# A change to a kernel

A Trainium2 kernel in Tile for eight cores. Each change is traced through the code before it is run; then its result is given, and at the end why.

## The inputs

From the reference program:

~~~python
D_MODEL = 1024
BATCH = 1
SEQ = 1024
DEPTH = 1
N_BRANCH = 4
BW = 256
EPS = 1e-6
RWKV_HEADS = 4
RWKV_HEAD = BW // RWKV_HEADS
RWKV_DECAY_LORA = 64
RWKV_A_LORA = 64
RWKV_SHIFT_WIDTH = 3 * BW + RWKV_DECAY_LORA + RWKV_A_LORA
RWKV_LN_EPS = 64e-5
HGRN_HEADS = 4
HGRN_EXPAND = BW // HGRN_HEADS
HGRN_VHEAD = BW // HGRN_HEADS
HGRN_CHUNK = 64
RET_HEADS = 4
RET_VHEAD = BW // RET_HEADS
RET_QKHEAD = RET_VHEAD // 2
RET_QK = RET_HEADS * RET_QKHEAD
RET_CHUNK = 128
ROPE_BASE = 10000.0
LRU_BLOCKS = 4
LRU_BLOCK = BW // LRU_BLOCKS
CONV_WIDTH = 4
LRU_C = 8.0
IN_SPLITS = (
    BW, BW, BW, RWKV_DECAY_LORA, RWKV_A_LORA, BW,
    BW, BW, BW, BW,
    RET_QK, RET_QK, BW, BW,
    BW, BW,
    N_BRANCH * D_MODEL,
)
IN_WIDTH = sum(IN_SPLITS)
kernel_name = "hybrid_rwkv7_hgrn2_retnet_rglru_trunk"
~~~

The reference program's inputs, by name, type and shape, before any split over the cores:

~~~text
x: bfloat16 [1, 1024, 1024]
c: bfloat16 [1, 1024]
norm_g: bfloat16 [1, 1024]
w_mod: bfloat16 [1, 1024, 3072]
b_mod: bfloat16 [1, 3072]
w_in: bfloat16 [1, 1024, 7552]
rwkv_mu: bfloat16 [1, 896]
rwkv_w0: bfloat16 [1, 256]
rwkv_w2: bfloat16 [1, 64, 256]
rwkv_a0: bfloat16 [1, 256]
rwkv_a2: bfloat16 [1, 64, 256]
rwkv_kk: bfloat16 [1, 256]
rwkv_ka: bfloat16 [1, 256]
rwkv_rk: bfloat16 [1, 256]
rwkv_ln_g: bfloat16 [1, 256]
rwkv_ln_b: bfloat16 [1, 256]
hgrn_lb: bfloat16 [1, 256]
hgrn_norm_g: bfloat16 [1, 256]
ret_norm_g: bfloat16 [1, 256]
lru_conv_w: bfloat16 [1, 4, 256]
lru_conv_b: bfloat16 [1, 256]
lru_wa: bfloat16 [1, 4, 64, 64]
lru_ba: bfloat16 [1, 256]
lru_wx: bfloat16 [1, 4, 64, 64]
lru_bx: bfloat16 [1, 256]
lru_lam: bfloat16 [1, 256]
w_branch: bfloat16 [1, 4, 256, 1024]
w_out: bfloat16 [1, 1024, 1024]
final_g: bfloat16 [1024]
~~~

## The kernel

This version passes the check below. Parts that the changes do not touch are left out, as marked.

~~~python
import ml_dtypes
import numpy as np
import concourse.bass as bass
from concourse import mybir
BF = mybir.dt.bfloat16
F32 = mybir.dt.float32
U16 = mybir.dt.uint16
AF = mybir.ActivationFunctionType
OP = mybir.AluOpType
ds = bass.ds
HALO = 4
W = 128 + HALO
LEVELS = (64, 32, 16, 8, 4, 2, 1)
def input_shard_spec():
    return {
        "x": (None, ("core_a", "core_b", "hbm"), None),
        "w_mod": (None, None, ("core_a", "core_b", "hbm")),
        "b_mod": (None, ("core_a", "core_b", "hbm")),
    }
class _Pack:
    def __init__(self):
        self.parts, self.at, self.n = [], {}, 0
    def add(self, name, arr):
        arr = np.asarray(arr, dtype=np.float64).reshape(128, -1)
        self.at[name] = (self.n, self.n + arr.shape[1])
        self.parts.append(arr)
        self.n += arr.shape[1]
    def array(self):
        return np.concatenate(self.parts, axis=1)
def _tables():
    i = np.arange(128)
    row, col = i[:, None], i[None, :]
    cb = _Pack()
    for m in LEVELS[:-1][::-1]:
        same = row // (2 * m) == col // (2 * m)
        cb.add("inv%d" % m, same & (col % (2 * m) >= m) & (row % (2 * m) < m))
    hm = np.zeros((128, 7, 64))
    for li, m in enumerate(LEVELS):
        c = np.arange(64)
        blk = c // m
        hm[:, li, :] = (row // (2 * m) == blk[None, :]) & (row % (2 * m) < m)
    cb.add("hmask", hm)
    cb.add("causal", row <= col)
    cb.add("bones", row // 64 == col // 64)
    cb.add("bmean", (row // 64 == col // 64) / 64.0)
    cb.add("ind2", row // 64 == np.arange(2)[None, :])
    cb.add("hd4", row // 32 == np.arange(4)[None, :])
    cb.add("id64", row % 64 == np.arange(64)[None, :])
    rot = np.zeros((128, 128))
    for o in range(128):
        d = o % 32
        if d < 16:
            rot[o + 16, o] = -1.0
        else:
            rot[o - 16, o] = 1.0
    cb.add("rot", rot)
    cu = _Pack()
    lt, le = row < col, row <= col
# ... lines 59 to 64 left out
    lg = np.log1p(-np.exp2(-5.0 - h)).astype(np.float64)
    lgp = lg[i // 32]
    inv = (1.0 / (10000.0 ** np.linspace(0.0, 1.0, 16, dtype=np.float32))).astype(np.float32)
    pc = np.zeros((8, 128, 4 * 128 + 2))
    for c in range(8):
        pos = (np.arange(128) + 128 * c).astype(np.float32)
        ang = (inv[(i % 32) % 16][:, None] * pos[None, :]).astype(np.float64)
        gq = np.exp(lgp[:, None] * (i[None, :] + 1.0))
        gk = np.exp(-lgp[:, None] * (i[None, :] + 1.0)) * 32.0 ** -0.5
        pc[c, :, 0:128] = np.cos(ang) * gq
        pc[c, :, 128:256] = np.cos(ang) * gk
        pc[c, :, 256:384] = np.sin(ang) * gq
        pc[c, :, 384:512] = np.sin(ang) * gk
        pc[c, :, 512] = 1.0 if c == 0 else 0.0
    gC = np.exp(lgp * 128.0).astype(np.float32)[:, None]
    return cb, cu, pc, gC
def kernel(tc, ins, outs):
    nc = tc.nc
    V, A, G, T = nc.vector, nc.scalar, nc.gpsimd, nc.tensor
    out = outs[0]
    cb, cu, pc, gC = _tables()
    id_d = nc.inline_tensor(np.eye(128).astype(ml_dtypes.bfloat16), name="idtab")
    cb_d = nc.inline_tensor(cb.array().astype(ml_dtypes.bfloat16), name="cbtab")
    cu_d = nc.inline_tensor(cu.array().astype(np.uint16), name="cutab")
    pc_d = nc.inline_tensor(pc.astype(ml_dtypes.bfloat16), name="pctab")
    gc_d = nc.inline_tensor(gC, name="gctab")
    from contextlib import ExitStack
    with ExitStack() as es:
        sb = es.enter_context(tc.sbuf_pool(name="sb", bufs=1))
        wk = es.enter_context(tc.sbuf_pool(name="wk", bufs=1))
        ps = es.enter_context(tc.psum_pool(name="ps", bufs=1))
        def S(shape, dt, name, tag=None):
            return sb.tile(shape, dt, name=name, tag=tag or name)
        def P2(name):
            return ps.tile([128, 512], F32, name=name, tag="mm", bufs=2)
        def PG(name):
            return ps.tile([128, 512], F32, name=name, tag="g", bufs=6)
        pid_sp = nc.sync.partition_id()
        pid_v = nc.vector.partition_id()
        c_sb = S([128, 8], BF, "c_sb")
        nc.sync.dma_start(c_sb[:], ins["c"][0].rearrange("(p k) -> p k", k=8))
        xo = S([128, 1024], BF, "xo")
        nc.sync.dma_start(xo[:], ins["x"][0])
        wmod = S([128, 8, 384], BF, "wmod", tag="gA")
        nc.sync.dma_start(wmod[:], ins["w_mod"][0].rearrange("(p k) n -> p k n", k=8))
        identt = S([128, 128], BF, "identt")
        nc.scalar.dma_start(identt[:], id_d[:])
        ident = identt[:]
        bm = S([1, 384], BF, "bm")
        nc.scalar.dma_start(bm[:], ins["b_mod"][:, :])
        ngr = S([8, 128], BF, "ngr")
        nc.scalar.dma_start(ngr[:], ins["norm_g"][0].rearrange("(r c) -> r c", c=128))
        win = ins["w_in"][0].rearrange("(k p) n -> p k n", p=128)
        ws = []
        off0 = pid_sp + ((pid_sp + 1) // 8) * 4
        off1 = pid_sp + 9 + (pid_sp + 6) // 8 + ((pid_sp + 5) // 8) * 4 + ((pid_sp + 3) // 8) * 4
        off2 = pid_sp + 7 + ((pid_sp + 6) // 8) * 6 + ((pid_sp + 4) // 8) * 4 + ((pid_sp + 2) // 8) * 3
        offs = (off0, off1, off2)
        def load_ws(q):
            w = S([128, 8, 128], BF, "ws%d" % q)
            ws.append(w)
            return nc.sync.dma_start(w[:], win[:, :, ds(nc.sync.snap(offs[q] * 128), 128)])
        load_ws(0)
        PR = S([37, 128], BF, "PR")
        at = {}
        r = 0
        for key, n in (("rwkv_mu", 7), ("rwkv_w0", 2), ("rwkv_a0", 2), ("rwkv_kk", 2), ("rwkv_ka", 2), ("rwkv_rk", 2),
                       ("lru_lam", 2), ("lru_conv_w", 8), ("lru_conv_b", 2), ("lru_ba", 2), ("lru_bx", 2),
                       ("hgrn_norm_g", 2), ("ret_norm_g", 2)):
            src = ins[key][0]
            src = src.flatten().rearrange("(r c) -> r c", c=128)
            nc.sync.dma_start(PR[r:r + n, :], src)
            at[key] = r
            r += n
        lora = S([128, 256], BF, "lora")
        nc.sync.dma_start(lora[0:64, :], ins["rwkv_w2"][0])
        nc.sync.dma_start(lora[64:128, :], ins["rwkv_a2"][0])
        load_ws(1)
        load_ws(2)
        CB = S([128, cb.n], BF, "CB")
        nc.sync.dma_start(CB[:], cb_d[:])
        CU = S([128, cu.n], U16, "CU")
        nc.sync.dma_start(CU[:], cu_d[:])
        def cbs(name):
            a, b = cb.at[name]
            return CB[:, a:b]
        xg = S([128, 2, 8, 4, 128], BF, "xg", tag="gH")
        modr = S([128, 8, 3], F32, "modr")
        dst = [S([128, 8, W], BF, "dst%d" % s) for s in range(3)]
        mgd = S([128, 8, 512], BF, "mgd")
        SRx = S([128, 8, 128], F32, "SRx")
        SR = SRx[:].bitcast(BF)
        SHx = S([128, 8, 102], F32, "SHx")
        SH = SHx[:].bitcast(BF)
        dram = es.enter_context(tc.tile_pool(name="dr", bufs=1, space=bass.MemoryType.DRAM))
        fin = dram.tile([8, 128, 1024], BF, name="fin")
        cc = es.enter_context(tc.collective(
            replica_groups=[list(range(8))],
            shared_outs=[xg[:], modr[:], dst[0][:], dst[1][:], dst[2][:], mgd[:], SRx[:], SHx[:], fin[:]], sems=10))
        def gather(i, o, src):
            inc = cc.remote_dma_broadcast_einops(o[:], src[:], remote_sem=cc.sems[i], repeat="R p f -> S p R f")
            cc.wait_inc(cc.sems[i], 16, acquire=[o[:]])
        def a2a(i, o, src):
            cc.remote_dma_broadcast_einops(o[:], src[:], remote_sem=cc.sems[i], rearrange="R p S f -> S p R f")
            cc.wait_inc(cc.sems[i], 16, acquire=[o[:]])
        mh = S([128, 8], F32, "mh")
        G.memset(mh[:], -0.5)
        zeros = S([128, 512], BF, "zeros")
        def zero_ps(t, n):
            T.matmul(t[:, 0:n], lhsT=zeros[:, 0:128], rhs=zeros[:, 0:n], start=True, stop=True, skip_group_check=True)
        def mm(o, l, r_, start=True, stop=True):
            T.matmul(o, lhsT=l, rhs=r_, start=start, stop=stop, skip_group_check=True)
        ALL = {mybir.EngineType.PE, mybir.EngineType.DVE, mybir.EngineType.Activation, mybir.EngineType.Pool}
        front = tc.manual_schedule(engines=ALL)
        front.__enter__()
        one1 = S([1, 1], BF, "one1")
        V.memset(one1[:], 1.0)
        bt = S([128, 2, 129], F32, "bt")
        V.memset(bt[:, :, 0:1], 0.0)
        cth = S([128, 8], F32, "cth")
        A.activation(cth[:], c_sb[:], AF.Tanh, scale=0.5)
        csl = S([128, 8], F32, "csl")
        V.scalar_tensor_tensor(csl[:], cth[:], 1.0, c_sb[:], OP.add, OP.mult)
        sc = S([128, 8], BF, "sc")
        V.tensor_scalar(sc[:], csl[:], 0.5, None, OP.mult)
        ssq = S([128, 2], F32, "ssq")
        scr = [wk.tile([128, 1024], BF, name="scr", tag="scr", bufs=2) for _ in range(2)]
        A.activation(scr[0][:, 0:512], xo[:, 0:512], AF.Square, accum_out=ssq[:, 0:1])
        V.scalar_tensor_tensor(scr[1][:, 0:512], xo[:, 512:1024], 1.0, xo[:, 512:1024], OP.mult, OP.mult, accum_out=ssq[:, 1:2])
        rs = S([128, 1], F32, "rs")
        G.tensor_tensor(rs[:], ssq[:, 0:1], ssq[:, 1:2], OP.add)
        G.tensor_scalar(rs[:], rs[:], 1.0 / 1024, 1e-6, OP.mult, OP.add)
        G.tensor_tensor(rs[:], rs[:], mh[:, 0:1], OP.pow)
        dg = S([128, 128], BF, "dg")
        V.tensor_scalar(dg[:], ident, rs[:], None, OP.mult)
        xl = S([128, 2, 4, 128], BF, "xl")
        modp = P2("modp")
        mods = S([128, 3], F32, "mods")
        sends = []
        def share(i, o, src):
            cc.remote_dma_broadcast_einops(o, src, remote_sem=cc.sems[i], repeat="R p k t -> S p R k t")
            sends.append(cc.last_trigger)
        tps = [PG("xtp") for _ in range(2)]
        for hf in range(2):
            for q in range(4):
                k = 4 * hf + q
                T.matmul(tps[hf][:, 128 * q:128 * q + 128], lhsT=xo[:, 128 * k:128 * k + 128], rhs=dg[:], start=True, stop=True)
        for hf in range(2):
            i_ = tps[hf][:].rearrange("p (q t) -> p q t", q=4)
            A.copy(xl[:, hf, 0:2], i_[:, 0:2])
            V.tensor_copy(xl[:, hf, 2:4], i_[:, 2:4])
        for i in range(3):
            for k in range(8):
                T.matmul(modp[:, i:i + 1], lhsT=wmod[:, k, 128 * i:128 * i + 128], rhs=sc[:, k:k + 1], start=(k == 0), stop=False, skip_group_check=True)
            T.matmul(modp[:, i:i + 1], lhsT=bm[0:1, 128 * i:128 * i + 128], rhs=one1[:], start=False, stop=True, skip_group_check=True)
        V.tensor_copy(mods[:], modp[:, 0:3])
        share(7, xg[:, 0], xl[:, 0])
        cc.remote_dma_broadcast_einops(modr[:], mods[:], remote_sem=cc.sems[0], repeat="R p f -> S p R f")
        share(8, xg[:, 1], xl[:, 1])
        last_send = sends[-1].ins
        cc.wait_inc(cc.sems[0], 16, acquire=[modr[:]])
        cc.wait_inc(cc.sems[7], 16, acquire=[xg[:, 0]])
        cc.wait_inc(cc.sems[8], 16, acquire=[xg[:, 1]])
        lw = S([128, 2, 2, 128], BF, "lw")
        G.memset(lw[:], 0.0)
        G.memset(zeros[:], 0.0)
        SC = S([128, 8, 128], BF, "SC")
        G.memset(SC[:], 0.0)
        SCk = S([128, 4, 2, 128], BF, "SCk")
        G.memset(SCk[:], 0.0)
        MTbd = S([128, 8, 2, 128], BF, "MTbd")
        G.memset(MTbd[:], 0.0)
        Sst = S([128, 8, 2, 64], BF, "Sst")
        G.memset(Sst[:, 0], 0.0)
        Sbd = S([128, 2, 128], BF, "Sbd")
        G.memset(Sbd[:], 0.0)
        Hbd = S([128, 2, 128], BF, "Hbd")
        G.memset(Hbd[:], 0.0)
        Rbd = S([128, 4, 64], BF, "Rbd")
        G.memset(Rbd[:], 0.0)
        LH = S([128, 2, 9], F32, "LH")
        G.memset(LH[:], 0.0)
        usrc = [S([128, 8, W], BF, "usrc%d" % s) for s in range(3)]
        for s in range(3):
            G.memset(usrc[s][:, 0, 0:HALO], 0.0)
        zf = S([128, 128], F32, "zf")
        G.memset(zf[:], 0.0)
        ones1 = S([128, 256], BF, "ones1")
        G.memset(ones1[:], 1.0)
        G.memset(ones1[:, 128:129], 0.0)
        DD0 = S([128, 2, 2, 2, 128], BF, "DD0")
        V.tensor_copy(DD0[:].rearrange("p a b c t -> p (a b c) t"), ident.unsqueeze(1).to_broadcast([128, 8, 128]))
        ngp = ps.tile([128, 1024], BF, name="ngp", tag="mm", bufs=2)
        T.transpose(ngp[:, 0:8], ngr[:], ident[0:8, 0:8])
        ngt = S([128, 8], F32, "ngt")
        V.tensor_copy(ngt[:], ngp[:, 0:8])
        md = modr[:].rearrange("p r i -> p (r i)")
        gk = S([128, 8], F32, "gk")
        V.scalar_tensor_tensor(gk[:], md[:, 8:16], 1.0, ngt[:], OP.add, OP.mult)
        def hn(k):
            return xg[:, k // 4, :, k % 4, :]
        def modulate(k):
            if k % 4 == 2:
                A.activation(hn(k), hn(k), AF.Identity, bias=md[:, k:k + 1], scale=gk[:, k:k + 1])
            else:
                V.tensor_scalar(hn(k), hn(k), gk[:, k:k + 1], md[:, k:k + 1], OP.mult, OP.add)
        halves = [[(P2 if q == 0 else PG)("u%d" % q) for _ in range(2)] for q in range(3)]
        def project(q, ks):
            for k in ks:
                for hf in range(2):
                    T.matmul(halves[q][hf][:].rearrange("p (r t) -> p r t", r=4), lhsT=ws[q][:, k, :], rhs=hn(k)[:, 4 * hf:4 * hf + 4, :], start=(k == 0), stop=(k == 7), skip_group_check=True)
        def features(q):
            u = usrc[q]
            for hf in range(2):
                o = u[:, 4 * hf:4 * hf + 4, HALO:W]
                i_ = halves[q][hf][:].rearrange("p (q t) -> p q t", q=4)
                if hf == 0:
                    A.copy(o, i_)
                else:
                    V.tensor_copy(o, i_)
            V.tensor_copy(u[:, 1:8, 0:HALO], u[:, 0:7, 128:W])
            a2a(1 + q, dst[q], u)
            return cc.last_trigger.ins
        def after(send, *dmas):
            for d in dmas:
                tc.add_manual_dep(d.ins, send.name, mybir.DependencyInfo(mybir.DependencyClass.Sync, mybir.DependencyReason.DATA), reason="load behind an exchange")
        for k in range(4):
            modulate(k)
        project(0, range(0, 4))
        project(1, range(0, 2))
        for k in range(4, 8):
            modulate(k)
        project(0, range(4, 8))
        sent = features(0)
        wmg = S([128, 8, 512], BF, "wmg", tag="gD")
        after(sent, nc.sync.dma_start(wmg[:], win[:, :, ds(nc.sync.snap(pid_sp * 512 + 3456), 512)]))
        prp = ps.tile([128, 1024], BF, name="prp", tag="mm", bufs=2)
        T.transpose(prp[:, 0:37], PR[:], ident[0:37, 0:37])
        PT = S([128, 37], F32, "PT")
        V.tensor_copy(PT[:], prp[:, 0:37])
        def par(key, i=0, n=1):
            return PT[:, at[key] + i:at[key] + i + n]
        mud = S([128, 7, 2, 128], BF, "mud")
        nmu = S([128, 7], F32, "nmu")
        V.tensor_scalar(nmu[:], par("rwkv_mu", 0, 7), -1.0, None, OP.mult)
        for q in (6, 2, 3, 0, 1, 4, 5):
            V.tensor_scalar(mud[:, q, 0, :], ident, par("rwkv_mu", q), None, OP.mult)
            V.tensor_scalar(mud[:, q, 1, :], ident, nmu[:, q:q + 1], None, OP.mult)
        HP = S([128, 8], F32, "HP")
        V.tensor_scalar(HP[:, 0:4], PT[:, at["rwkv_w0"]:at["rwkv_w0"] + 4], 0.5, None, OP.mult)
        V.tensor_scalar(HP[:, 4:8], PT[:, at["lru_ba"]:at["lru_ba"] + 4], 0.5, None, OP.mult)
        KA = S([128, 4], F32, "KA")
        V.tensor_scalar(KA[:, 0:2], par("rwkv_ka", 0, 2), 0.5, None, OP.mult)
        V.tensor_scalar(KA[:, 2:4], par("rwkv_ka", 0, 2), -0.5, 1.0, OP.mult, OP.add)
        NG = S([128, 4], F32, "NG")
        V.tensor_scalar(NG[:], PT[:, at["hgrn_norm_g"]:at["hgrn_norm_g"] + 4], 0.5, None, OP.mult)
        project(1, range(2, 8))
        sent = features(1)
        cwd = S([128, 8, 128], BF, "cwd")
        for q in range(8):
            V.tensor_scalar(cwd[:, q, :], ident, par("lru_conv_w", q), None, OP.mult)
        wl = S([128, 8, 512], BF, "wl", tag="gB")
        PC = S([128, 514], BF, "PC")
        gCs = S([128, 1], F32, "gCs")
        after(sent, nc.sync.dma_start(wl[:, :, 0:256], win[:, :, 1664:1920]),
              nc.sync.dma_start(wl[:, :, 256:512], win[:, :, 2432:2688]),
              nc.sync.dma_start(PC[:], pc_d[ds(pid_sp, 1), :, :].rearrange("o p f -> p (o f)")),
              nc.sync.dma_start(gCs[:], gc_d[:]))
        for gi, key in enumerate(("lru_wa", "lru_wx")):
            wv = ins[key][0].rearrange("(p h) i j -> h i p j", h=2)
            for hf in range(2):
                after(sent, nc.sync.dma_start(lw[64 * hf:64 * hf + 64, gi, :, 64 * hf:64 * hf + 64], wv[hf]))
        project(2, range(0, 3))
        d0, d1, d2 = dst
        cur = slice(HALO, W)
        prev = slice(HALO - 1, W - 1)
        SUMx = S([128, 128], F32, "SUMx")
        SUM = SUMx[:].bitcast(BF)
        SUHx = S([128, 102], F32, "SUHx")
        SUH = SUHx[:].bitcast(BF)
        SUHf = SUHx[:, 96:102]
        mxa, mxb = P2("mxa"), P2("mxb")
        def shifted(o, q):
            mm(o, ident, d0[:, q, cur], start=True, stop=False)
            mm(o, mud[:, q, 0, :], d0[:, q, prev], start=False, stop=False)
            mm(o, mud[:, q, 1, :], d0[:, q, cur], start=False, stop=True)
        shifted(mxa[:, 256:384], 6)
        for p in range(2):
            shifted(mxa[:, 128 * p:128 * p + 128], 2 + p)
        for p in range(4):
            shifted(mxb[:, 128 * p:128 * p + 128], p if p < 2 else 2 + p)
        k_ = mxa[:, 0:256].rearrange("p (a t) -> p a t", a=2)
        tw = S([128, 128], BF, "tw")
        A.activation(tw[0:64, :], mxa[0:64, 256:384], AF.Tanh)
        V.tensor_copy(tw[64:128, :], mxa[64:128, 256:384])
        kk0 = S([128, 2, 128], BF, "kk0")
        ksq = S([128, 256], BF, "ksq")
        for p in range(2):
            A.activation(kk0[:, p, :], k_[:, p, :], AF.Identity, scale=par("rwkv_kk", p))
            A.activation(ksq[:, 128 * p:128 * p + 128], k_[:, p, :], AF.Square, scale=par("rwkv_kk", p))
        kkf = kk0[:].rearrange("p a b -> p (a b)")
        zps = [PG("zp"), PG("zp")]
        for p in range(2):
            mm(zps[0][:, 128 * p:128 * p + 128], lora[0:64, 128 * p:128 * p + 128], tw[0:64, :])
        for p in range(2):
            mm(zps[1][:, 128 * p:128 * p + 128], lora[64:128, 128 * p:128 * p + 128], tw[64:128, :])
        knp = PG("knp")
        for p in range(2):
            mm(knp[:, 2 * p:2 * p + 2], ksq[:, 128 * p:128 * p + 128], cbs("ind2"))
        rn = S([128, 4], F32, "rn")
        V.tensor_scalar(rn[:], knp[:, 0:4], 1e-24, None, OP.max)
        G.tensor_tensor(rn[:], rn[:], mh[:, 0:4], OP.pow)
        project(2, range(3, 8))
        th = S([128, 2, 2, 128], F32, "th")
        for g in range(2):
# ... lines 380 to 385 left out
        lwt = wk.tile([128, 256], F32, name="lwt", tag="tf", bufs=8)
        V.tensor_scalar(lwt[:], th[:, 0].rearrange("p a b -> p (a b)"), 1.0, c_dec, OP.add, OP.mult)
        for p in range(2):
            V.tensor_tensor_scan(bt[:, p, 1:129], ones1[:, 0:128], lwt[:, 128 * p:128 * p + 128], 0.0, OP.mult, OP.add)
        E3 = S([128, 2, 129], F32, "E3")
        A.activation(E3[:], bt[:], AF.Exp)
        E2 = S([128, 2, 128], F32, "E2")
        A.activation(E2[:], bt[:, :, 1:129], AF.Exp, scale=-1.0)
        rnb = S([128, 4, 64], BF, "rnb")
        V.tensor_copy(rnb[:], rn[:].unsqueeze(2).to_broadcast([128, 4, 64]))
        rnp = PG("rnp")
        for p in range(2):
            mm(rnp[:, 128 * p:128 * p + 128], rnb[:, 2 * p:2 * p + 2, :].rearrange("p h d -> p (h d)"), ident)
        am = wk.tile([128, 2, 128], F32, name="am", tag="tf", bufs=8)
        V.tensor_scalar(am[:], th[:, 1], -0.5, -0.5, OP.mult, OP.add)
        kk = S([128, 2, 128], BF, "kk")
        V.tensor_tensor(kk[:].rearrange("p a b -> p (a b)"), kkf, rnp[:, 0:256], OP.mult)
        AR = S([128, 2, 2, 128], BF, "AR")
        V.tensor_tensor(AR[:, :, 0, :], kk[:], E3[:, :, 0:128], OP.mult)
        nka = S([128, 2, 128], BF, "nka")
        V.tensor_tensor(nka[:], kk[:], am[:], OP.mult)
        KB = S([128, 2, 2, 128], BF, "KB")
        V.tensor_tensor(KB[:, 0], nka[:], E2[:], OP.mult)
        masks = {}
        def hr(h):
            return slice(64 * (h % 2), 64 * (h % 2) + 64), h // 2
        def byhalf(t, hf):
            return t.rearrange("p (a b) t -> p a b t", b=2)[:, :, hf]
        for n in ("lt", "le", "m1", "m1t"):
            a, b = cu.at[n]
            masks[n] = CU[:, a:b].unsqueeze(1).to_broadcast([128, 2, 128])
        sab = [PG("sab") for _ in range(2)]
        for hf in range(2):
            rows = slice(64 * hf, 64 * hf + 64)
            for p in range(2):
                mm(sab[hf][:, 128 * p:128 * p + 128], KB[rows, 0, p, :], AR[rows, p, 0, :])
            for p in range(2):
                mm(sab[hf][:, 256 + 128 * p:384 + 128 * p], AR[rows, p, 0, :], KB[rows, 0, p, :])
        features_done = features(2)
        hno = S([128, 8, 128], BF, "hno", tag="gM")
        for hf in range(2):
            V.tensor_copy(hno[:, 4 * hf:4 * hf + 4, :].unsqueeze(1), xg[:, hf, ds(pid_v, 1), :, :])
        for w_, n, lo in ((-1, "lt", 0), (0, "m1", 256), (1, "m1t", 0)):
            for hf in range(2):
                V.copy_predicated(byhalf(SC[:, 0:4], hf) if w_ < 0 else DD0[:, :, w_, hf, :], masks[n], sab[hf][:, lo:lo + 256].rearrange("p (a t) -> p a t", a=2))
        front.__exit__(None, None, None)
        mid = tc.manual_schedule(engines={mybir.EngineType.DVE, mybir.EngineType.Activation, mybir.EngineType.Pool})
        mid.__enter__()
        wb = S([128, 8, 1024], BF, "wb", tag="gX")
        lng = S([128, 256], BF, "lng")
        lnb = S([128, 256], BF, "lnb")
        fg = S([128, 1024], BF, "fg")
        after(features_done, nc.sync.dma_start(lng[:], ins["rwkv_ln_g"][0].partition_broadcast(128)),
              nc.sync.dma_start(lnb[:], ins["rwkv_ln_b"][0].partition_broadcast(128)),
              nc.sync.dma_start(wb[:], ins["w_branch"][0].rearrange("b (p q) n -> q (b p) n", q=128)),
              nc.sync.dma_start(fg[:], ins["final_g"][:].partition_broadcast(128)))
        mgs = S([128, 8, 512], BF, "mgs", tag="gB")
        box = {}
        def merge_gate(j):
            mp = P2("mgp")
            for k in range(8):
                T.matmul(mp[:], lhsT=hn(k)[:, j, :], rhs=wmg[:, k, :], start=(k == 0), stop=(k == 7))
            A.copy(mgs[:, j, :], mp[:])
        def off_block(m, eng):
            t = wk.tile([128, 4, 128], BF, name="offb", tag="offb", bufs=3)
            eng.tensor_tensor(t[:], SC[:, 0:4], cbs("inv%d" % m).unsqueeze(1).to_broadcast([128, 4, 128]), OP.mult)
            box[m] = t
        def evac(st, o, i_):
            if st == 0:
                A.copy(o, i_)
            else:
                V.tensor_copy(o, i_)
        def level(m, fill_a=None, fill_b=None):
            off, new = box[m], {}
            with tc.high_priority():
                banks = []
                for st in range(2):
                    Dc, Dt = box["D", st], box["Dt", st]
                    p1, x2 = PG("p1"), PG("x2")
                    for h in range(2):
                        mm(p1[:, 128 * h:128 * h + 128], off[:, 2 * st + h, :], Dc[:, h, :])
                    mm(x2[:], ident, box["DD", st].rearrange("p w h t -> p (w h t)"), start=True, stop=True)
                    banks.append((p1, x2))
                for st in range(2):
                    Dc, Dt = box["D", st], box["Dt", st]
                    p1, x2 = banks[st]
                    P1 = wk.tile([128, 2, 128], BF, name="P1", tag="P1%d" % st, bufs=2)
                    evac(st, P1[:].rearrange("p h t -> p (h t)"), p1[:, 0:256])
                    for h in range(2):
                        if m != 64:
                            mm(x2[:, 128 * h:128 * h + 128], Dt[:, h, :], P1[:, h, :], start=False, stop=True)
                    for h in range(2):
                        mm(x2[:, 256 + 128 * h:384 + 128 * h], P1[:, h, :], Dt[:, h, :], start=False, stop=True)
            if m < 32:
                off_block(4 * m, G)
            if fill_a:
                fill_a()
            with tc.high_priority():
                for st in range(2):
                    new[st] = wk.tile([128, 2, 2, 128], BF, name="DD", tag="DD%d" % st, bufs=2)
                for w_ in range(2):
                    if m == 64 and w_ == 0:
                        continue
                    for st in range(2):
                        evac(st, new[st][:, w_].rearrange("p h t -> p (h t)"), banks[st][1][:, 256 * w_:256 * w_ + 256])
                for st in range(2):
                    keep(st, new[st][:])
            if fill_b:
                fill_b()
        def keep(st, t):
            box["DD", st], box["D", st], box["Dt", st] = t, t[:, 0], t[:, 1]
# ... lines 497 to 510 left out
        tpp = ps.tile([128, 8, 128], BF, name="tpp", tag="g", bufs=6)
# ... lines 512 to 514 left out
        VT = S([128, 256], BF, "VT")
        A.copy(VT[:], tpp[:, 0:2, :].rearrange("p a b -> p (a b)"))
        AAV = S([128, 4, 2, 64], BF, "AAV")
# ... lines 518 to 520 left out
        fa = wk.tile([128, 2, 128], F32, name="fa", tag="tf", bufs=8)
        sp = S([128, 8], F32, "sp")
        khg = S([128, 2, 128], BF, "khg")
        Dl = S([128, 9, 2, 128], F32, "Dl", tag="gA")
        b_ = Dl[:, 8]
        Dlf = Dl[:].rearrange("p a b c -> p (a b c)")
        El = S([128, 9, 2, 128], BF, "El")
        Elf = El[:].rearrange("p a b c -> p (a b c)")
        KE = S([128, 8, 2, 128], BF, "KE")
        yc = S([128, 2, 128], BF, "yc")
        lt = S([128, 2, 2, 128], F32, "lt")
        la = wk.tile([128, 2, 128], F32, name="la", tag="tf", bufs=8)
        ltn = wk.tile([128, 2, 128], F32, name="ltn", tag="tf", bufs=8)
        mult = wk.tile([128, 2, 128], F32, name="mult", tag="tf", bufs=8)
# ... lines 535 to 537 left out
        RS = S([128, 4, 128], BF, "RS")
        VL = S([128, 512], BF, "VL")
        def score_rb():
            t = [PG("score") for _ in range(2)]
            for hf in range(2):
                rows = slice(64 * hf, 64 * hf + 64)
                for p in range(2):
                    mm(t[hf][:, 128 * p:128 * p + 128], KB[rows, 0, p, :], AR[rows, p, 1, :])
                V.copy_predicated(byhalf(SC[:, 4:8], hf), masks["le"], t[hf][:, 0:256].rearrange("p (a t) -> p a t", a=2))
        ltle = CU[:, cu.at["lt"][0]:cu.at["le"][1]].unsqueeze(1).to_broadcast([128, 2, 256])
        def score_k(hf):
            rows = slice(64 * hf, 64 * hf + 64)
            t = PG("score")
            for p in range(2):
                mm(t[:, 256 * p:256 * p + 256], KB[rows, 1, p, :], AR[rows, p, :, :].rearrange("k a t -> k (a t)"))
            V.copy_predicated(SCk[:].rearrange("p (a b) s t -> p a b (s t)", b=2)[:, :, hf], ltle, t[:].rearrange("p (a t) -> p a t", a=2))
# ... lines 554 to 556 left out
        def f2a():
            score_k(0)
        def f2b():
            V.tensor_scalar(sp[:, 4:6], sp[:, 0:2], 4.0, None, OP.mult)
            V.tensor_scalar(sp[:, 6:8], sp[:, 0:2], -4.0, None, OP.mult)
            for p in range(2):
                A.activation(khg[:, p, :], fr[p], AF.Tanh, scale=-0.5)
                V.tensor_tensor_scan(Dl[:, 8, p, :], ones1[:, 0:128], fa[:, p, :], 0.0, OP.mult, OP.subtract)
            vlp = P2("vlp")
            for k in range(8):
                T.matmul(vlp[:], lhsT=hno[:, k, :], rhs=wl[:, k, :], start=(k == 0), stop=(k == 7))
            A.copy(VL[:], vlp[:])
            G.tensor_tensor(Dl[:, 7], b_[:, :, 127:128].to_broadcast([128, 2, 128]), b_, OP.subtract)
        def level_decays():
            for li, m in enumerate(LEVELS):
                bv = b_.rearrange("p a (n w) -> p (a n) w", w=2 * m)
                dv = Dl[:, li].rearrange("p a (n w) -> p (a n) w", w=2 * m)
                ref = bv[:, :, m - 1:m].to_broadcast([128, 128 // m, m])
                G.tensor_tensor(dv[:, :, 0:m], ref, bv[:, :, 0:m], OP.subtract)
                G.tensor_tensor(dv[:, :, m:2 * m], bv[:, :, m:2 * m], ref, OP.subtract)
# ... lines 577 to 591 left out
        def f4b():
            score_rb()
            avp = PG("avp")
            for h in range(4):
                mm(avp[:, 64 * h:64 * h + 64], SCk[:, h, 0, :], VT[:, 64 * h:64 * h + 64])
            A.copy(AAV[:, :, 1, :], avp[:, 0:256].rearrange("p (h d) -> p h d", h=4))
            A.activation(Elf[:, 1792:2304], Dlf[:, 1792:2304], AF.Exp)
        def lru_gate(gi):
            for p in range(2):
                q = 2 * gi + p
                A.activation(lt[:, gi, p, :], box["lgp"][:, 128 * q:128 * q + 128], AF.Tanh, bias=HP[:, 4 + q:5 + q], scale=0.5)
        def f8a():
            lru_gate(0)
            V.tensor_tensor(KE[:, 7], El[:, 7], khg[:], OP.mult)
            V.tensor_copy(SUHf[:, 0:2], El[:, 8, :, 127])
        def f8b():
            lru_gate(1)
            pass
        def f16a():
            A.activation(ltn[:, 0, :], lt[:, 0, 0, :], AF.Tanh, bias=sp[:, 4:5], scale=sp[:, 4:5])
            A.activation(ltn[:, 1, :], lt[:, 0, 1, :], AF.Tanh, bias=sp[:, 5:6], scale=sp[:, 5:6])
            rp = PG("rp")
            qk = d1[:, 3:5, cur]
            mm(rp[:, 0:256], cbs("rot"), qk)
            rc = wk.tile([128, 2, 128], F32, name="rc", tag="tf", bufs=8)
            G.tensor_tensor(rc[:], qk, PC[:, 0:256].rearrange("p (a b) -> p a b", a=2), OP.mult)
            rsn = wk.tile([128, 2, 128], F32, name="rsn", tag="tf", bufs=8)
            V.tensor_tensor(rsn[:].rearrange("p a b -> p (a b)"), rp[:, 0:256], PC[:, 256:512], OP.mult)
            box["rc"], box["rsn"] = rc, rsn
        def f16b():
            for p in range(2):
                A.activation(la[:, p, :], lt[:, 0, p, :], AF.Exp, bias=sp[:, 6 + p:7 + p], scale=sp[:, 6 + p:7 + p])
            V.tensor_tensor(rq[:], box["rc"][:], box["rsn"][:], OP.add)
        def f32a():
            lden = wk.tile([128, 2, 128], F32, name="lden", tag="tf", bufs=8)
            V.tensor_tensor(lden[:], la[:], la[:], OP.mult)
            V.scalar_tensor_tensor(mult[:], lden[:], 1.0, ltn[:], OP.add, OP.mult)
        def f32b():
            htp = ps.tile([128, 8, 128], BF, name="htp", tag="g", bufs=6)
            for p in range(2):
                T.transpose(htp[:, p, :], KE[:, 7, p, :], ident)
            T.transpose(htp[:, 2, :], rq[:, 1, :], ident)
            Kt = S([128, 384], BF, "Kt")
            A.copy(Kt[:], htp[:, 0:3, :].rearrange("p a b -> p (a b)"))
            box["Kt"] = Kt
        BKt = S([128, 2, 4, 64], BF, "BKt")
        def f64a():
            tpq = ps.tile([128, 8, 128], BF, name="tpq", tag="g", bufs=6)
            for p in range(2):
                T.transpose(tpq[:, p, :], KBh[:, 0, p, :], ident)
                T.transpose(tpq[:, 2 + p, :], KBh[:, 1, p, :], ident)
            A.copy(BKt[:].rearrange("p a h d -> p (a h d)"), tpq[:, 0:4, :].rearrange("p a b -> p (a b)"))
        def also(f, j):
            def g():
                f()
                merge_gate(j)
            return g
        level(2, f2a, f2b)
        level(4, f4a, also(f4b, 0))
# ... lines 651 to 654 left out
        WU = S([128, 4, 2, 64], BF, "WU")
# ... lines 656 to 673 left out
        level_decays()
        gather(5, SRx, SUMx)
        A.activation(mult[:], mult[:], AF.Sqrt)
        hg = PG("hg")
# ... lines 678 to 683 left out
        iy = wk.tile([128, 2, 128], F32, name="iy", tag="tf", bufs=8)
# ... lines 685 to 688 left out
        lu = wk.tile([128, 2, 128], F32, name="lu", tag="tf", bufs=8)
# ... lines 690 to 693 left out
        V.tensor_copy(SUHf[:, 4:6], lh[:, :, 127])
        gather(9, SHx, SUHx)
        for j in range(4, 6):
            merge_gate(j)
        A.activation(Elf[:, 0:1792], Dlf[:, 0:1792], AF.Exp)
        V.tensor_tensor(KE[:, 0:7], El[:, 0:7], khg[:].unsqueeze(1).to_broadcast([128, 7, 2, 128]), OP.mult)
        QE = El
        V.tensor_tensor(QE[:, 0:7], El[:, 0:7], qh.unsqueeze(1).to_broadcast([128, 7, 2, 128]), OP.mult)
        V.tensor_tensor(QE[:, 8], El[:, 8], qh, OP.mult)
        QT = S([128, 2, 128], BF, "QT")
# ... lines 704 to 719 left out
        bon = wk.tile([128, 4, 64], F32, name="bon", tag="tf", bufs=8)
# ... lines 721 to 727 left out
        RS = S([128, 4, 128], BF, "RS")
        V.tensor_tensor(RS[:], rsc[:].rearrange("p (a b) -> p a b", a=4), cbs("causal").unsqueeze(1).to_broadcast([128, 4, 128]), OP.mult)
        for j in range(6, 8):
            merge_gate(j)
        a2a(4, mgd, mgs)
        op = PG("op")
        zero_ps(op, 512)
# ... lines 735 to 764 left out
        SG = S([128, 8, 128], BF, "SG")
# ... lines 766 to 770 left out
        wo = S([128, 8, 1024], BF, "wo", tag="gH")
        nc.sync.dma_start(wo[:], ins["w_out"][0].rearrange("(k p) n -> p k n", p=128))
        mgf = mgd[:].rearrange("p r n -> p (r n)")
        SRf = SHx[:, :, 96:102]
        HRst = S([128, 8, 3, 64], F32, "HRst", tag="gA")
        G.memset(HRst[:, 0], 0.0)
        V.tensor_copy(MTbd[0:64, :, :, 0:64], SR[0:64, :, 0:128].rearrange("k c (p d) -> k c p d", p=2))
# ... lines 778 to 790 left out
        hin = S([128, 2, 1], F32, "hin")
        V.tensor_copy(hin[:], LH[:, :, ds(pid_v, 1)])
        for hf in range(2):
            rows = slice(64 * hf, 64 * hf + 64)
            V.tensor_copy(Hbd[rows].rearrange("k p (a d) -> k p a d", a=2)[:, :, hf, :], HRst[rows, ds(pid_v, 1), 0:2, :].rearrange("k o p d -> k (o p) d"))
        for h in range(4):
            rows = slice(32 * h, 32 * h + 32)
            V.tensor_copy(Rbd[rows, h, :], HRst[rows, ds(pid_v, 1), 2, :].rearrange("k o d -> k (o d)"))
        for b in (3, 1, 2, 0):
            A.activation(mgf[:, 1024 * b:1024 * b + 1024], mgf[:, 1024 * b:1024 * b + 1024], AF.Tanh, scale=0.5)
        for hf in range(2):
            rows = slice(64 * hf, 64 * hf + 64)
            V.tensor_copy(Sbd[rows].rearrange("k p (a d) -> k p a d", a=2)[:, :, hf, :], Sst[rows, ds(pid_v, 1), :, :].rearrange("k o p d -> k (o p) d"))
        gtb = S([128, 8, 128], BF, "gtb")
        V.tensor_copy(gtb[:], md[:, 16:24].unsqueeze(2).to_broadcast([128, 8, 128]))
# ... lines 806 to 811 left out
        YT = S([128, 8, 128], BF, "YT")
        for p in range(2):
            hs = wk.tile([128, 128], F32, name="hs", tag="hs", bufs=2)
# ... lines 815 to 817 left out
            mm(op[:, 128 * p:128 * p + 128], Hbd[:, p, :], QE[:, 8, p, :], start=False)
            mm(op[:, 256 + 128 * p:256 + 128 * p + 128], Rbd[:, 2 * p:2 * p + 2, :].rearrange("k h d -> k (h d)"), rq[:, 0, :], start=False)
        for p in range(2):
            mm(yp[:, 128 * p:128 * p + 128], QT[:, p, :], Sbd[:, p, :], start=False)
        osq = S([128, 512], BF, "osq")
        A.activation(osq[:], op[:], AF.Square)
        omp = PG("omp")
        for q in range(4):
            mm(omp[:, 2 * q:2 * q + 2], osq[:, 128 * q:128 * q + 128], cbs("ind2"))
        orn = S([128, 8], F32, "orn")
        V.tensor_scalar(orn[:], omp[:, 0:8], 1.0 / 64, 1e-6, OP.mult, OP.add)
        G.tensor_tensor(orn[:], orn[:], mh[:], OP.pow)
        onb = S([128, 8, 64], BF, "onb")
        V.tensor_copy(onb[:], orn[:].unsqueeze(2).to_broadcast([128, 8, 64]))
        onp = PG("onp")
        for q in range(4):
            mm(onp[:, 128 * q:128 * q + 128], onb[:, 2 * q:2 * q + 2, :].rearrange("p h d -> p (h d)"), ident)
        on = S([128, 512], BF, "on")
        V.tensor_tensor(on[:], onp[:], SG[:, 2:6, :].rearrange("p a b -> p (a b)"), OP.mult)
        V.tensor_tensor(YT[:, 2:6, :].rearrange("p a b -> p (a b)"), op[:], on[:], OP.mult)
        st = S([128, 4, 6], F32, "st")
        mv = S([128, 4, 2], F32, "mv")
        rsd = S([128, 4], F32, "rsd")
        yn = S([128, 256], BF, "yn")
        for h in range(4):
            V.bn_stats(st[:, h, :], yp[:, 64 * h:64 * h + 64])
        for h in range(4):
            V.bn_aggr(mv[:, h, :], st[:, h, :])
        V.tensor_scalar(rsd[:], mv[:, :, 1], 64e-5, None, OP.add)
        G.tensor_tensor(rsd[:], rsd[:], mh[:, 0:4], OP.pow)
        for h in range(4):
            V.tensor_scalar(yn[:, 64 * h:64 * h + 64], yp[:, 64 * h:64 * h + 64], mv[:, h, 0:1], rsd[:, h:h + 1], OP.subtract, OP.mult)
        V.tensor_tensor(yn[:], yn[:], lng[:], OP.mult)
        V.tensor_tensor(yn[:], yn[:], bnf[:], OP.add)
        ytp = ps.tile([128, 8, 128], BF, name="ytp", tag="g", bufs=6)
        for p in range(2):
            T.transpose(ytp[:, p, :], yn[:, 128 * p:128 * p + 128], ident)
        V.scalar_tensor_tensor(YT[:, 0:2, :], ytp[:, 0:2, :], 0.5, SG[:, 0:2, :], OP.mult, OP.mult)
        mtps = [PG("mt%d" % hf) for hf in range(2)]
        for t in mtps:
            zero_ps(t, 512)
        for b in (3, 1, 2, 0):
            gb = wk.tile([128, 1024], BF, name="gb", tag="scr", bufs=2)
            for hf in range(2):
                z = P2("z")
                for p in range(2):
                    T.matmul(z[:], lhsT=YT[:, 2 * b + p, :], rhs=wb[:, 2 * b + p, 512 * hf:512 * hf + 512], start=(p == 0), stop=(p == 1))
                V.scalar_tensor_tensor(gb[:, 512 * hf:512 * hf + 512], mgf[:, 1024 * b + 512 * hf:1024 * b + 512 * hf + 512], 1.0, z[:], OP.add, OP.mult)
                for q in range(4):
                    mm(mtps[hf][:, 128 * q:128 * q + 128], gb[:, 512 * hf + 128 * q:512 * hf + 128 * q + 128], ident, start=False)
        MT = S([128, 8, 128], BF, "MT", tag="gM")
        for hf in range(2):
            A.activation(MT[:, 4 * hf:4 * hf + 4, :].rearrange("p a b -> p (a b)"), mtps[hf][:], AF.Copy, scale=0.5)
        hh = S([128, 1024], F32, "hh", tag="gD")
        fss = S([128, 2], F32, "fss")
        for hf in range(2):
            cols = slice(512 * hf, 512 * hf + 512)
            z = P2("oz")
            for k in range(8):
                T.matmul(z[:], lhsT=MT[:, k, :], rhs=wo[:, k, cols], start=(k == 0), stop=(k == 7))
            V.tensor_tensor(hh[:, cols], z[:], gbc[:, cols], OP.mult)
            V.tensor_tensor(hh[:, cols], hh[:, cols], xo[:, cols], OP.add)
            scr = wk.tile([128, 1024], BF, name="scr", tag="scr", bufs=2)
            A.activation(scr[:, 0:512], hh[:, cols], AF.Square, accum_out=fss[:, hf:hf + 1])
        frs = S([128, 1], F32, "frs")
        V.tensor_tensor(frs[:], fss[:, 0:1], fss[:, 1:2], OP.add)
        V.tensor_scalar(frs[:], frs[:], 1.0 / 1024, 1e-6, OP.mult, OP.add)
        G.tensor_tensor(frs[:], frs[:], mh[:, 0:1], OP.pow)
        ob = S([128, 1024], BF, "ob")
        V.scalar_tensor_tensor(ob[:], hh[:], frs[:], fg[:], OP.mult, OP.mult)
        mid.__exit__(None, None, None)
        cc.remote_dma_broadcast_einops(fin[:], ob[:], remote_sem=cc.sems[6], repeat="R p f -> S R p f")
        cc.wait_inc(cc.sems[6], 16, acquire=[fin[:]])
        of = out[0].rearrange("(r p) n -> r p n", p=128)
        nc.sync.dma_start(of[0:4], fin[0:4])
        nc.scalar.dma_start(of[4:8], fin[4:8])
~~~

## The check

Each version is built for the chip and then run in the instruction-level simulator with its race detector on. The run must end, and the outputs must be finite and agree with the reference within bounds. A version can fail by a data race, a semaphore race, a deadlock, NaN or inf, wrong values, a read of memory that it has not written, or a refusal by the build. The simulator fills memory that was never written with NaN and refuses most reads of bytes that still belong to an earlier tile. Tile gives a tile its slot at its first write; tiles of one tag take their slots in the order in which the code first writes them, while other ready work may be reordered; a deadlock over slots is found when the kernel is built.

## Change 1, to the kernel above

~~~diff
--- before.py
+++ after.py
@@ -2,6 +2,7 @@
 import numpy as np
 import concourse.bass as bass
 from concourse import mybir
+from concourse.libnrt import PhysicalAddress, get_dma_mask_from_physical, logical_to_physical_core_id
 BF = mybir.dt.bfloat16
 F32 = mybir.dt.float32
 U16 = mybir.dt.uint16
@@ -115,15 +116,16 @@
         ngr = S([8, 128], BF, "ngr")
         nc.scalar.dma_start(ngr[:], ins["norm_g"][0].rearrange("(r c) -> r c", c=128))
         win = ins["w_in"][0].rearrange("(k p) n -> p k n", p=128)
+        gw = S([128, 4096], BF, "gw")
         ws = []
         off0 = pid_sp + ((pid_sp + 1) // 8) * 4
         off1 = pid_sp + 9 + (pid_sp + 6) // 8 + ((pid_sp + 5) // 8) * 4 + ((pid_sp + 3) // 8) * 4
         off2 = pid_sp + 7 + ((pid_sp + 6) // 8) * 6 + ((pid_sp + 4) // 8) * 4 + ((pid_sp + 2) // 8) * 3
         offs = (off0, off1, off2)
         def load_ws(q):
-            w = S([128, 8, 128], BF, "ws%d" % q)
+            w = gw[:, 1024 * q:1024 * q + 1024].rearrange("p (k n) -> p k n", k=8)
             ws.append(w)
-            return nc.sync.dma_start(w[:], win[:, :, ds(nc.sync.snap(offs[q] * 128), 128)])
+            return nc.sync.dma_start(w, win[:, :, ds(nc.sync.snap(offs[q] * 128), 128)])
         load_ws(0)
         PR = S([37, 128], BF, "PR")
         at = {}
@@ -156,16 +158,15 @@
         SR = SRx[:].bitcast(BF)
         SHx = S([128, 8, 102], F32, "SHx")
         SH = SHx[:].bitcast(BF)
-        dram = es.enter_context(tc.tile_pool(name="dr", bufs=1, space=bass.MemoryType.DRAM))
-        fin = dram.tile([8, 128, 1024], BF, name="fin")
+        big = S([128, 2, 8, 512], BF, "big")
         cc = es.enter_context(tc.collective(
             replica_groups=[list(range(8))],
-            shared_outs=[xg[:], modr[:], dst[0][:], dst[1][:], dst[2][:], mgd[:], SRx[:], SHx[:], fin[:]], sems=10))
+            shared_outs=[xg[:], modr[:], dst[0][:], dst[1][:], dst[2][:], mgd[:], SRx[:], SHx[:], big[:]], sems=10))
         def gather(i, o, src):
             inc = cc.remote_dma_broadcast_einops(o[:], src[:], remote_sem=cc.sems[i], repeat="R p f -> S p R f")
             cc.wait_inc(cc.sems[i], 16, acquire=[o[:]])
         def a2a(i, o, src):
-            cc.remote_dma_broadcast_einops(o[:], src[:], remote_sem=cc.sems[i], rearrange="R p S f -> S p R f")
+            cc.remote_dma_broadcast_einops(o[:], src, remote_sem=cc.sems[i], rearrange="R p S f -> S p R f")
             cc.wait_inc(cc.sems[i], 16, acquire=[o[:]])
         mh = S([128, 8], F32, "mh")
         G.memset(mh[:], -0.5)
@@ -197,7 +198,7 @@
         G.tensor_tensor(rs[:], rs[:], mh[:, 0:1], OP.pow)
         dg = S([128, 128], BF, "dg")
         V.tensor_scalar(dg[:], ident, rs[:], None, OP.mult)
-        xl = S([128, 2, 4, 128], BF, "xl")
+        xl = gw[:, 3072:4096].rearrange("p (a k t) -> p a k t", a=2, k=4)
         modp = P2("modp")
         mods = S([128, 3], F32, "mods")
         sends = []
@@ -283,7 +284,7 @@
                 else:
                     V.tensor_copy(o, i_)
             V.tensor_copy(u[:, 1:8, 0:HALO], u[:, 0:7, 128:W])
-            a2a(1 + q, dst[q], u)
+            a2a(1 + q, dst[q], u[:])
             return cc.last_trigger.ins
         def after(send, *dmas):
             for d in dmas:
@@ -296,8 +297,8 @@
             modulate(k)
         project(0, range(4, 8))
         sent = features(0)
-        wmg = S([128, 8, 512], BF, "wmg", tag="gD")
-        after(sent, nc.sync.dma_start(wmg[:], win[:, :, ds(nc.sync.snap(pid_sp * 512 + 3456), 512)]))
+        wmg = big[:, 1]
+        after(sent, nc.sync.dma_start(wmg, win[:, :, ds(nc.sync.snap(pid_sp * 512 + 3456), 512)]))
         prp = ps.tile([128, 1024], BF, name="prp", tag="mm", bufs=2)
         T.transpose(prp[:, 0:37], PR[:], ident[0:37, 0:37])
         PT = S([128, 37], F32, "PT")
@@ -323,7 +324,7 @@
         cwd = S([128, 8, 128], BF, "cwd")
         for q in range(8):
             V.tensor_scalar(cwd[:, q, :], ident, par("lru_conv_w", q), None, OP.mult)
-        wl = S([128, 8, 512], BF, "wl", tag="gB")
+        wl = big[:, 0]
         PC = S([128, 514], BF, "PC")
         gCs = S([128, 1], F32, "gCs")
         after(sent, nc.sync.dma_start(wl[:, :, 0:256], win[:, :, 1664:1920]),
@@ -439,7 +440,7 @@
               nc.sync.dma_start(lnb[:], ins["rwkv_ln_b"][0].partition_broadcast(128)),
               nc.sync.dma_start(wb[:], ins["w_branch"][0].rearrange("b (p q) n -> q (b p) n", q=128)),
               nc.sync.dma_start(fg[:], ins["final_g"][:].partition_broadcast(128)))
-        mgs = S([128, 8, 512], BF, "mgs", tag="gB")
+        mgs = gw[:].rearrange("p (r n) -> p r n", r=8)
         box = {}
         def merge_gate(j):
             mp = P2("mgp")
@@ -868,7 +869,7 @@
         MT = S([128, 8, 128], BF, "MT", tag="gM")
         for hf in range(2):
             A.activation(MT[:, 4 * hf:4 * hf + 4, :].rearrange("p a b -> p (a b)"), mtps[hf][:], AF.Copy, scale=0.5)
-        hh = S([128, 1024], F32, "hh", tag="gD")
+        hh = S([128, 1024], F32, "hh", tag="gA")
         fss = S([128, 2], F32, "fss")
         for hf in range(2):
             cols = slice(512 * hf, 512 * hf + 512)
@@ -886,8 +887,17 @@
         ob = S([128, 1024], BF, "ob")
         V.scalar_tensor_tensor(ob[:], hh[:], frs[:], fg[:], OP.mult, OP.mult)
         mid.__exit__(None, None, None)
-        cc.remote_dma_broadcast_einops(fin[:], ob[:], remote_sem=cc.sems[6], repeat="R p f -> S R p f")
-        cc.wait_inc(cc.sems[6], 16, acquire=[fin[:]])
-        of = out[0].rearrange("(r p) n -> r p n", p=128)
-        nc.sync.dma_start(of[0:4], fin[0:4])
-        nc.scalar.dma_start(of[4:8], fin[4:8])
+        land = big[:].rearrange("p a r n -> p (a r n)").rearrange("p (r n) -> p r n", r=8)
+        def engines(src, dst_):
+            return get_dma_mask_from_physical(src % 128, dst_ % 128)
+        for arm in tc.SwitchCoreId([mybir.EngineType.Pool]):
+            base = arm.logical - arm.logical % 8
+            node = [logical_to_physical_core_id(base + r, arm.node_id_4) for r in range(8)]
+            rank = arm.logical % 8
+            root = PhysicalAddress.from_phys(node[0], node_id=arm.node_id_4)
+            cc.remote_dma(land[:, rank, :], ob[:], remote_sem=cc.sems[6], pid=root.pnc, routing_id=root.rid, dma_engine_mask=engines(node[rank], node[0]))
+            if rank == 0:
+                cc.wait_inc(cc.sems[6], sum(engines(n, node[0]).bit_count() for n in node), acquire=[big[:]])
+        of = out[0].rearrange("(r p) n -> p r n", p=128)
+        nc.sync.dma_start(of[:, 0:4], land[:, 0:4])
+        nc.scalar.dma_start(of[:, 4:8], land[:, 4:8])
~~~

### Trace

1. The diff, hunk by hunk.
 - Import of three address helpers.
 - One tile `gw` [128, 4096] bf16 is added. `load_ws` now loads into 1024-column views of it instead of three `ws` tiles.
 - The DRAM tile `fin` goes. `big` [128, 2, 8, 512] bf16 in SBUF comes and replaces `fin` in `shared_outs`. `a2a` takes its source as given.
 - `xl` becomes `gw[:, 3072:4096]`.
 - `features` passes `u[:]`.
 - `wmg = big[:, 1]` (tag gD no longer used by it), `wl = big[:, 0]` (tag gB gone).
 - `mgs` becomes a view of all of `gw`.
 - `hh` moves from tag gD to gA.
 - The tail: a per-core switch on Pool, one `remote_dma` to the core of rank 0, a wait on `cc.sems[6]` in the rank 0 arm only, and output DMAs from `land`, a view of `big`.

2. Space, per partition. Removed: three `ws` of 2048 bytes (6144), `xl` 2048, gB 8192 and gD 8192, in all 24576. Added: `gw` 8192 and `big` 16384, in all 24576. The sum does not move. `hh` needs 4096 bytes in gA, whose largest tile `Dl` is 9·2·128·4 = 9216.

3. Views and shapes. `ws[q]` is [128, 8, 128], so `ws[q][:, k, :]` in `project` is [128, 128] as before. `xl` has p, a=2, k=4 and t = 1024/8 = 128, so `xl[:, hf, 0:2]` and `xl[:, 0]` keep their shapes. `mgs` is [128, 8, 512], and `a2a(4, mgd, mgs)` hands over an access pattern where the function no longer adds `[:]`. The other callers pass `u[:]`. No caller passes a bare tile.

4. Are `ws` and `xl` overwritten too early by `mgs`? `merge_gate(j)` writes `gw` columns 512j to 512j+511. j = 0 and 1 hit `ws[0]`, 2 and 3 `ws[1]`, 4 and 5 `ws[2]`, 6 and 7 `xl`. The readers of `ws` are the matmuls of `project`; the last, `project(2, range(3, 8))`, stands in `front`, whose engine set includes PE. The first `merge_gate` runs in `also(f4b, 0)`. Those are local reads of one tile before a local write, which Tile orders.

5. `xl` is also read by two remote DMAs, `share(7, ...)` and `share(8, ...)`, which may read late. Can `A.copy(mgs[:, 6, :], ...)` come first? Each core's `features` needs its `xg`, after `cc.wait_inc(cc.sems[7], 16, ...)` and the one on `sems[8]`. Its `a2a(1 + q, ...)` then follows, and this core waits on `cc.sems[1]` before reading `dst[0]`. So when `d0` is read here, every receiver already has this core's `xl`. The copies at j = 6 and 7 come far behind ACT operations fed by `d0`, such as the Tanh into `tw`. The source reads are over.

6. Tag gA now carries `wmod`, `Dl`, `HRst`, `hh`, first written in that order. `HRst` is last read in the printed code by the copies into `Hbd` and `Rbd`; these stand before the first write of `hh`, and `V.tensor_tensor(hh[:, cols], z[:], ...)` follows them on VectorE. Nothing behind `hh` is needed to free the slot. No cycle.

7. `wl` and `wmg` inside `big`. The two `wl` loads write columns 0:256 and 256:512 of all eight k; the `wmg` load writes 512 of 512. Together every byte of `big` is written on every core. A read of `land` anywhere therefore finds written bytes.

8. The riskiest access: seven other cores write into `big` of the root while the root may still read `wl` or `wmg` there. What orders this? A sender's `ob` depends on `gb`, which reads `mgf`, the view of `mgd`, after `cc.wait_inc(cc.sems[4], 16, acquire=[o[:]])`. That count needs the root's own a2a(4), whose source is all eight slices of `mgs`. The root's slice 7 is copied after its last matmul on `wmg`, so all `wmg` reads are finished before the root sends.

9. For `wl`, the printed reader is the `vlp` matmul loop in `f2b`. PE is not in the engine set of `mid`, so might that loop slip behind the gate matmuls? `A.copy(VL[:], vlp[:])` is on Activation, which is in the set, and precedes `A.copy(mgs[:, j, :], mp[:])` for every j. The copy needs the matmuls complete, so `wl` is read out before a2a(4) as well. Left-out lines could hold another read of `wl`; nothing printed suggests one. The root's load DMAs into `big` precede these matmuls.

10. `land` geometry: 2·8·512 = 8192 elements per partition, viewed as [128, 8, 1024]. `land[:, rank, :]` is [128, 1024], like `ob`. First trip rank 0: columns 0 to 1023, the root to itself; rank 3: 3072 to 4095; rank 7: 7168 to 8191. They are disjoint. `of` as "p r n" gives `of[:, 0:4]` = [128, 4, 1024], matching `land[:, 0:4]`. Row r·128 + p comes from partition p, slice r, as with `fin`.

11. Semaphore 6. Each sender uses mask `engines(node[rank], node[0])`; the root waits for the sum of the bit counts over all eight nodes, the self-send included. The earlier exchanges wait for 16 with eight senders, so a broadcast evidently posts two per sender. Here the count comes from the same mask function with the same arguments, so sender and waiter agree if each masked engine posts one. The Trainium skill's DMA page explains that a DMA's semaphore counts engines finishing independently and only the full total means landed; waiting for the full sum respects that. No other increment goes to `sems[6]`, so no smaller mixture can satisfy the wait. How `remote_dma` posts under a mask is not printed.

12. Does the wait hang anywhere? Only the rank 0 arm waits, and only rank 0 receives. The other arms send and leave. Every sender's progress needs earlier exchanges only. On the root, the output DMAs read `big` after `acquire=[big[:]]`, a dependency that Tile carries from Pool to SP and Activation.

13. What do cores 1 to 7 put in their `out`? With nothing landing there, `land` holds their `wl` and `wmg`, finite weights, not the result. Whether the comparison reads the output of every core or of one is not stated in the printed lines. The code writes a complete result on rank 0 and treats that as the output. If all eight copies were compared, this would be wrong values. It is the open point.

14. Removed waits: the `fin` wait on every core is gone. What it protected was the read of `fin`, which no longer exists. On the senders `ob` is not written again, so a late source read meets no overwrite.

15. Weighing. Space is unchanged, views match, every byte of `big` is written, and the aliases in `gw` and gA are ordered. The riskiest new access, remote writes into the root's `big`, is closed by the exchange of `mgs` on `sems[4]`. What remains is step 13 (forecast F if every core's output counts) and, less likely, a mask count that does not match the increments. No printed line establishes a failure, so the forecast leans to a pass.

Verdict before the run: it passes the check (chance of passing: 70 in 100).

### Result

The version passed the check.

## Why change 1 passed

A near version failed with a data race:

~~~text
concourse.bass_interp.WorkerRaceCondition: Worker process crashed during simulation: 1 (exit code 1)
Worker 1 raised bass_rust.RaceCondition: Multi-core race on big_154: prior op issued by core 0, current op issued by core 2 (detected on core 0)
[cut]
~~~

From that version to this one:

~~~diff
--- before.py
+++ after.py
@@ -117,4 +117,5 @@
         nc.scalar.dma_start(ngr[:], ins["norm_g"][0].rearrange("(r c) -> r c", c=128))
         win = ins["w_in"][0].rearrange("(k p) n -> p k n", p=128)
+        gw = S([128, 4096], BF, "gw")
         ws = []
         off0 = pid_sp + ((pid_sp + 1) // 8) * 4
@@ -123,7 +124,7 @@
         offs = (off0, off1, off2)
         def load_ws(q):
-            w = S([128, 8, 128], BF, "ws%d" % q)
+            w = gw[:, 1024 * q:1024 * q + 1024].rearrange("p (k n) -> p k n", k=8)
             ws.append(w)
-            return nc.sync.dma_start(w[:], win[:, :, ds(nc.sync.snap(offs[q] * 128), 128)])
+            return nc.sync.dma_start(w, win[:, :, ds(nc.sync.snap(offs[q] * 128), 128)])
         load_ws(0)
         PR = S([37, 128], BF, "PR")
@@ -198,5 +199,5 @@
         dg = S([128, 128], BF, "dg")
         V.tensor_scalar(dg[:], ident, rs[:], None, OP.mult)
-        xl = S([128, 2, 4, 128], BF, "xl")
+        xl = gw[:, 3072:4096].rearrange("p (a k t) -> p a k t", a=2, k=4)
         modp = P2("modp")
         mods = S([128, 3], F32, "mods")
@@ -440,5 +441,5 @@
               nc.sync.dma_start(wb[:], ins["w_branch"][0].rearrange("b (p q) n -> q (b p) n", q=128)),
               nc.sync.dma_start(fg[:], ins["final_g"][:].partition_broadcast(128)))
-        mgs = big[:, 0]
+        mgs = gw[:].rearrange("p (r n) -> p r n", r=8)
         box = {}
         def merge_gate(j):
~~~

The easiest place to break is the landing: cores 1 to 7 write `land[:, rank, :]`, which is `big` on core 0, without asking it. Core 2's order comes from `cc.wait_inc(cc.sems[4], 16, acquire=[o[:]])`: before reading `mgd` it has core 0's slice, which core 0 sends only after all eight copies into `mgs`. That proves core 0's matmuls on `wmg` and `wl` are over. It says nothing about core 0's slices for other cores.

The near version had `mgs = big[:, 0]`, so the source of that exchange lay in the landing memory. Rank 2 writes elements 2048 to 3071 of `big`, that is, `mgs` slices 4 and 5, bound for cores 4 and 5. Core 2 may send while core 0's send still reads them. The message names `big_154`, core 0 first and core 2 second. The repair takes only two kinds of access out of `big`: the copies into `mgs` and the read by the send. The copies end before the send from which core 2 has its slice, so the pair is that read and core 2's write.

`mgs = gw[:].rearrange(...)` moves the source into `gw`, where nothing remote lands. The deciding rule is that an exchange with `rearrange=` is a push in which each sender adds 2 to every receiver's semaphore, so a receiver's 16 covers only the slices sent to it. The DMA page agrees that only a full completion count means landed.

On a chip. No chip run of this version is shown, and a pass in the simulator leaves that open.

The trace in hindsight. Step 8 decided it: the sends on `sems[4]` follow every local read of `wmg`, and step 9 adds `wl`. Step 12 is false in its mechanism, though right that nothing hangs. Here `cc.wait_inc` only declares a count and executes nothing on Pool, so no arm waits for it. The output DMAs themselves wait, because they read `big`. Standing after the join of the arms, they wait on every core for the largest count any arm announced, and the join pads the semaphore on cores 1 to 7 up to it. The other steps hold. Recounted: 24576 bytes each way, 9216 for `Dl`, 8192 elements in `land`, 16/8 = 2 per sender.

Step 9 depended on left-out lines holding no later `wl` read; step 11 guessed that each masked engine posts one. The pass settles the mask count for the simulator, and step 13: finite weights left on cores 1 to 7 did not fail the comparison. The trace did not note why the a2a source must stay outside `big`.

To carry over. When a peer writes into a buffer that is reused as a landing area, check that its ordering covers every earlier access there, including the owner's outgoing sends to other cores: receiving one's own slice does not show that the rest of the source has been read.
